# A change to a kernel

A Trainium2 kernel in raw Bass. Each change is traced through the code before it is run; then its result is given, and at the end why.

## The inputs

From the reference program:

~~~python
D_MODEL = 1024
BATCH = 1
SEQ = 256
DEPTH = 2
GRID_W = 64
CTX_LEN = 256
RMS_EPS = 1e-6
ROPE_BASE = 10000.0
FNET_GROUPS = 4
FNET_GROUP_DIM = 64
FNET_WIDTH = FNET_GROUPS * FNET_GROUP_DIM
NA_HEADS = 12
NA_HEAD_DIM = 64
NA_WIDTH = NA_HEADS * NA_HEAD_DIM
NA_KH = 8
NA_KW = 16
NA_KEYW = 2 * NA_KW
NA_NCB = GRID_W // NA_KW
AB_IN = FNET_WIDTH + 3 * NA_WIDTH
AB_OUT = FNET_WIDTH + NA_WIDTH
RET_HEADS = 4
RET_DK = D_MODEL // RET_HEADS
RET_DV = 2 * RET_DK
RET_QK = RET_HEADS * RET_DK
RET_V = RET_HEADS * RET_DV
RET_IN = 2 * RET_QK + 2 * RET_V
RET_CHUNK = 128
N_EXPERTS = 16
N_GROUPS = 4
EXPERTS_PER_GROUP = N_EXPERTS // N_GROUPS
TOP_K = 2
D_EXPERT = D_MODEL // 2
DEPTH_2 = 1
EPS = 1e-6
ATTN_GROUPS = ((128, 1), (512, 4), (2048, 16))
N_GROUPS_2 = 3
HEADS_PER_GROUP = 8
HEAD_DIM = 64
ATTN_WIDTH = HEADS_PER_GROUP * HEAD_DIM
N_ATTN_HEADS = N_GROUPS_2 * HEADS_PER_GROUP
ATTN_QKV_COLS = N_GROUPS_2 * 3 * ATTN_WIDTH
NUM_BUCKETS = 32
REL_MAX_DISTANCE = 1024
def setup_inputs(seed=0):
    out = dict(first_inputs(seed))
    for name, value in second_inputs(seed + 1).items():
        if name != "x":
            out[name + "_2"] = value
    return out
def setup_inputs(seed=0):
    import zlib
    import numpy as np
    out = dict(_drawn_inputs(seed))
    spreads = {}
    factors = {'na_rpb': 8.0,
     'norm_w_2': 3.946,
     'q_norm_w_2': 8.0,
     'k_norm_w_2': 8.0,
     'rel_bias_2': 3.478,
     'lb_fwd_2': 3.077,
     'lb_bwd_2': 3.207,
     'hg_norm_w_2': 8.0}
    for name, (base, spread) in spreads.items():
        noise = np.random.default_rng([zlib.crc32(name.encode()), seed]).standard_normal(out[name].shape)
        drawn = base * np.exp(spread * noise) if base else spread * noise
        out[name] = jnp.asarray(drawn.astype(out[name].dtype))
    for name, factor in factors.items():
        out[name] = (out[name] * factor).astype(out[name].dtype)
    return out
~~~

## The kernel

This version passes the check below. Parts that the changes do not touch are left out, as marked.

~~~python
from contextlib import ExitStack
import numpy as np
import concourse.bass as bass
from concourse import mybir
F32 = mybir.dt.float32
ALU = mybir.AluOpType
ACT = mybir.ActivationFunctionType
AX = mybir.AxisListType
P = 128
D = 1024
KT = D // P
SEQ = 256
T = 2 * SEQ
CTX, LAT = slice(0, SEQ), slice(SEQ, T)
SLOTS = 3
BLK = 4096
BIG = 1e30
EPS = 1e-6
GRID_W = 64
ROWS = SEQ // GRID_W
NA_H = 12
NA_KH, NA_KW = 8, 16
RPB_W = 2 * NA_KW - 1
RPB_HEAD = (2 * NA_KH - 1) * RPB_W
HD = 64
RET_H = 4
EXPERTS = 16
AT_H = 8
AT_G = 3
GROUPS = ((128, 1), (512, 4), (2048, 16))
BUCKETS = 32
HG = 8
CH = 32
NCH = SEQ // CH
B_ADA = 0
B_MIX = B_ADA + 24
B_MIXO = B_MIX + 5
B_MOE0 = B_MIXO + 2
B_RET = B_MOE0 + 48
B_RETO = B_RET + 12
B_MOE1 = B_RETO + 4
B_Z1 = B_MOE1 + 48
B_IB = B_Z1 + 12
B_Z2 = B_IB + 2
B_V2 = B_Z2 + 7
B_PA = B_V2 + 3
B_PB = B_PA + 1
B_WO = B_PB + 2
N_BLK = B_WO + 2
def columns(*parts):
    at, out = 0, {}
    for name, n in parts:
        out[name] = slice(at, at + n)
        at += n
    return out, at
CST, CST_N = columns(("ident", P), ("ones", P), ("ones64", P), ("flip", P), ("flip64", P), ("tie", 16))
CA, CA_N = columns(("dft64", 2 * P), ("cos", 2 * SEQ), ("msin", 2 * SEQ), ("keep8", GRID_W), ("shut8", GRID_W))
CB, CB_N = columns(("rcos", SEQ), ("rsin", SEQ), ("ctx_f", 2 * SEQ), ("ctx_b", 2 * SEQ), ("lat_f", 2 * SEQ),
                   ("lat_b", 2 * SEQ), ("twice", 2 * SEQ))
CC, CC_N = columns(("runs", SEQ), ("mask_f", P), ("mask_b", P), ("onehot", 511), ("shut8", 511))
SM, SM_N = columns(("c2", 2 * KT), ("ada_b", 96), ("norm_g", 4 * KT), ("final_g", KT), ("norm_w2", KT),
# ... lines 62 to 69 left out
def constants():
    f = np.float32
    i128 = np.arange(P)
    cst = np.zeros((P, CST_N), f)
# ... lines 74 to 76 left out
    cst[:, CST["ones64"]] = same64
    cst[:, CST["flip"]] = np.eye(P)[::-1]
    cst[:, CST["flip64"]] = same64 * (i128[:, None] % HD + i128[None] % HD == HD - 1)
    cst[:, CST["tie"]] = (np.arange(4)[None, :] < np.arange(4)[:, None]).reshape(1, 16)
    ca = np.zeros((P, CA_N), f)
    w64 = 2 * np.pi * np.outer(np.arange(64), np.arange(64)) / 64
    same = (i128[:, None] // 64 == i128[None] // 64)
    ca[:, CA["dft64"]] = np.concatenate([np.tile(np.cos(w64), (2, 2)) * same, np.tile(np.sin(w64), (2, 2)) * same], 1)
# ... lines 85 to 116 left out
    sel = np.zeros((EXPERTS, EXPERTS, P), f)
    sel[np.arange(EXPERTS), np.arange(EXPERTS)] = 1
    return dict(cst=cst, ca=ca, cb=cb, cc=cc, sel=sel.reshape(EXPERTS, EXPERTS * P))
def build(nc, w_all, h0, smalls, rpb, cst_d, ca_d, cb_d, cc_d, sel_d, toep_d, out_d, dbg=None):
    ctx = ExitStack()
    with ctx:
        def sb(name, cols):
            return ctx.enter_context(nc.sbuf_tensor(name, [P, cols], F32))
        def sem(name):
            return ctx.enter_context(nc.semaphore(name))
        ps = ctx.enter_context(nc.psum_tensor("ps", [P, 8, 512], F32))
        ring = sb("ring", SLOTS * BLK)
        hT = sb("hT", KT * T)[:, :].rearrange("p (k t) -> p k t", k=KT)
        XT = sb("XT", KT * T)[:, :].rearrange("p (k t) -> p k t", k=KT)
        cst = sb("cst", CST_N)
        sm = sb("sm", SM_N)
        c2s = sb("c2s", 2 * KT)
        modc = sb("modc", 2 * 96)[:, :].rearrange("p (l m s) -> p l m s", l=2, s=2)
# ... lines 135 to 138 left out
        tick = ctx.enter_context(nc.sbuf_tensor("tick", [P, 32], mybir.dt.bfloat16))
        arena = sb("arena", 30400)
        def area(at, cols):
            assert at + cols <= 30400
            return arena[:, at:at + cols]
        ident = cst[:, CST["ident"]]
        ones = cst[:, CST["ones"]]
        ones64 = cst[:, CST["ones64"]]
        flip, flip64 = cst[:, CST["flip"]], cst[:, CST["flip64"]]
# ... lines 148 to 158 left out
        silu_b = area(12288, 1024).rearrange("p (b t) -> p b t", b=2)
        gated = area(13312, 1024).rearrange("p (b t) -> p b t", b=2)
        hid = area(14336, 2048).rearrange("p (m t) -> p m t", m=4)
        sel = area(16384, 2048).rearrange("p (e m) -> p e m", e=EXPERTS)
        rt = area(18432, 1024)
        gateT = area(19456, 512)
        qR = area(0, 2048).rearrange("p (h ab t) -> p h ab t", h=4, ab=2)
        kR = area(2048, 4096).rearrange("p (h ab t) -> p h ab t", h=4, ab=2)
        vR = area(6144, 8192).rearrange("p (t c) -> p t c", t=4)
        gR = area(14336, 4096).rearrange("p (m t) -> p m t", m=16)
# ... lines 169 to 197 left out
        probsT2 = area(0, 768).rearrange("p (k q) -> p k q", k=6)
        ir2 = area(768, 1024).rearrange("p (b t) -> p b t", b=2)
        stat2 = area(1792, 64)
        ld_cst, ld_sm, ld_h, ld_rpb, ld_ca, ld_cb, ld_cc, ld_sel = map(sem, (
            "ld_cst", "ld_sm", "ld_h", "ld_rpb", "ld_ca", "ld_cb", "ld_cc", "ld_sel"))
        ld_bias2 = [sem(f"ld_bias2{j}") for j in range(2)]
        w_full = [sem(f"w_full{j}") for j in range(SLOTS)]
# ... lines 205 to 207 left out
        res_done = sem("res_done")
        dve_step, act_step = sem("dve_step"), sem("act_step")
# ... lines 210 to 215 left out
        rt_mm, rt_sig, gate_ready, gT_mm, gT_ev, gb_mm, gb_ev = map(sem, (
            "rt_mm", "rt_sig", "gate_ready", "gT_mm", "gT_ev", "gb_mm", "gb_ev"))
        up1, up3, silu_rdy, gated_rdy, hid_rdy, dn_mm, dn_free = map(sem, (
            "up1", "up3", "silu_rdy", "gated_rdy", "hid_rdy", "dn_mm", "dn_free"))
        rp_mm, rp_ev, rope_done, lg_ready, dk_arg, dk_exp, dk_rdy, rs_mm, rs_rdy, ro_mm, ro_ev, rn_mm, rn_std, rn_rdy = \
            map(sem, ("rp_mm", "rp_ev", "rope_done", "lg_ready", "dk_arg", "dk_exp", "dk_rdy", "rs_mm", "rs_rdy",
                      "ro_mm", "ro_ev", "rn_mm", "rn_std", "rn_rdy"))
        y_mm, y_ev = sem("y_mm"), sem("y_ev")
# ... lines 224 to 234 left out
        def slot(n, pattern=None, **kw):
            s = ring[:, (n % SLOTS) * BLK:(n % SLOTS + 1) * BLK]
            return s.rearrange(pattern, **kw) if pattern else s
        NORM_COLS = [(0, T), (0, T), (0, T), (SEQ, T), (SEQ, T), (SEQ, T)]
        NA_UNITS = [(seg, h, q) for seg in (1, 0) for h in range(NA_H) for q in range(2)]
        AT_UNITS = [(h, q) for h in range(AT_H) for q in range(2)]
        def na_q(seg, q):
            return slice(seg * SEQ + q * P, seg * SEQ + (q + 1) * P)
        def half(h):
            return slice(HD * (h % 2), HD * (h % 2) + HD)
        block = ctx.enter_context(nc.Block())
        @block.sync
        def _(sp):
            sp.dma_start(sm[:, :], smalls).then_inc(ld_sm, 16)
            for j in range(SLOTS):
                sp.dma_start(slot(j), w_all[j]).then_inc(w_full[j], 16)
                if j == 0:
                    sp.dma_start(cst[:, :], cst_d).then_inc(ld_cst, 16)
                    sp.dma_start(hT, h0).then_inc(ld_h, 16)
            with sp.Fori(0, (N_BLK - SLOTS) // SLOTS) as i:
                for j in range(SLOTS):
                    sp.wait_ge(w_free, i * SLOTS + j + 1)
                    sp.dma_start(slot(j), w_all[i * SLOTS + SLOTS + j]).then_inc(w_full[j], 16)
            for n in range(N_BLK - (N_BLK - SLOTS) % SLOTS, N_BLK):
                sp.wait_ge(w_free, n - SLOTS + 1)
                sp.dma_start(slot(n), w_all[n]).then_inc(w_full[n % SLOTS], 16)
            sp.wait_ge(yo_ev, KT)
            sp.dma_start(out_d, XT[:, :, LAT]).then_inc(out_done, 16)
            sp.wait_ge(out_done, 16)
        @block.gpsimd
        def _(pool):
            pool.dma_start(ca, ca_d).then_inc(ld_ca, 16)
            for layer in range(2):
                pool.wait_ge(res_done, 2 * layer + 1)
                pool.dma_start(sel[0:EXPERTS], sel_d).then_inc(ld_sel, 16)
                pool.wait_ge(res_done, 2 * layer + 2)
                if layer == 0:
                    pool.dma_start(cb, cb_d).then_inc(ld_cb, 16)
            pool.dma_start(cc, cc_d).then_inc(ld_cc, 16)
            pool.wait_ge(tz_rdy, 1)
            pool.dma_start(toep_d, toep[0:24, :]).then_inc(tz_st, 16)
            pool.wait_ge(tz_st, 16)
            pool.wait_ge(hg_done, HG)
            for h in range(AT_H):
                if h >= 2:
                    pool.wait_ge(at_s, 2 * (h - 1))
                for q in range(2):
                    pool.dma_start(bias2[:, h % 2, q], bass.AP(
                        tensor=toep_d.tensor, offset=h * 512 + P - P * q,
                        ap=[[1, P], [AT_H * 512, AT_G], [1, SEQ]])).then_inc(ld_bias2[h % 2], 16)
        @block.tensor
        def _(pe):
            def arrive(n):
                pe.wait_ge(w_full[n % SLOTS], 16 * (n // SLOTS + 1))
            def chain(out, pairs):
                for i, (a, b) in enumerate(pairs):
                    last = nc.tensor.matmul(out, a, b, start=(i == 0), stop=(i == len(pairs) - 1))
                return last
            def release():
                nc.tensor.matmul(ps[0:32, 7, 0:2], tick[:, 0:32], tick[:, 0:2], start=True, stop=True).then_inc(w_free, 1)
            def norm(i):
                a, b = NORM_COLS[i]
                for k in range(KT):
                    pe.wait_ge(nm_sq, KT * i + k + 1)
                    last = nc.tensor.matmul(ps[:, 7, 0:b - a], ones, XT[:, k, a:b], start=(k == 0), stop=(k == KT - 1))
                last.then_inc(nm_ms, 1)
            def router(layer):
                tts = range(4) if layer == 0 else range(2)
                t0 = 0 if layer == 0 else SEQ
                w = sm[:, SM["router_w"]].rearrange("p (k e) -> p k e", k=KT)
                for tt in tts:
                    last = chain(ps[:, 0, tt * 16:tt * 16 + 16],
                                 [(XT[:, k, t0 + tt * P:t0 + (tt + 1) * P], w[:, k]) for k in range(KT)])
                last.then_inc(rt_mm, 1)
                pe.wait_ge(gate_ready, layer + 1)
                for tt in tts:
                    last = nc.tensor.matmul(ps[0:16, 1, tt * P:(tt + 1) * P], rt[:, tt * 16:tt * 16 + 16], ident,
                                            start=True, stop=True)
                last.then_inc(gT_mm, 1)
                pe.wait_ge(gT_ev, layer + 1)
                pe.wait_ge(ld_sel, 16 * (layer + 1))
                n = len(tts) * P
                for e in range(EXPERTS):
                    if e >= 4:
                        pe.wait_ge(gb_ev, EXPERTS * layer + e - 3)
                    nc.tensor.matmul(ps[:, 2 + e % 4, 0:n], sel[0:EXPERTS, e], gateT[0:EXPERTS, 0:n],
                                     start=True, stop=True).then_inc(gb_mm, 1)
                pe.wait_ge(gb_ev, EXPERTS * (layer + 1))
            def experts(layer):
                base = B_MOE0 if layer == 0 else B_MOE1
                t0, n = (0, T) if layer == 0 else (SEQ, SEQ)
                pe.sem_inc(hid_rdy, 2)
# ... lines 327 to 331 left out
                def arrive_e(e, n):
                    pe.wait_ge(w_full[n % SLOTS], e * 16 + 16 * (n // SLOTS + 1))
# ... lines 334 to 441 left out
            norm(1)
            pe.wait_ge(nm_x, 2 * KT)
            router(0)
            experts(0)
            norm(2)
            pe.wait_ge(nm_x, 3 * KT)
            unit = 0
# ... lines 449 to 494 left out
            norm(3)
            pe.wait_ge(nm_x, 4 * KT)
            router(1)
            experts(1)
            norm(4)
            norm(5)
            pe.wait_ge(nm_tmp, 6 * KT)
# ... lines 502 to 642 left out
        def _(act):
            def norm_in(i):
                a, b = NORM_COLS[i]
                if i == 0:
                    act.wait_ge(ld_h, 16)
                elif i < 5:
                    act.wait_ge(res_done, i)
                else:
                    act.wait_ge(nm_tmp, 5 * KT)
                for k in range(KT):
                    nc.scalar.activation(XT[:, k, a:b], hT[:, k, a:b], ACT.Square).then_inc(nm_sq, 1)
                act.wait_ge(nm_ms, i + 1)
                nc.scalar.activation(inv_rms[:, 0:b - a], ps[:, 7, 0:b - a], ACT.Sqrt, bias=eps_col, scale=1.0 / D).then_inc(nm_std, 1)
            def norm_out(i):
                a, b = NORM_COLS[i]
                act.wait_ge(mod_ready, i // 2 + 1)
                for k in range(KT):
                    act.wait_ge(nm_tmp, KT * i + k + 1)
                    for seg in range(a // SEQ, 2):
                        part = XT[:, k, seg * SEQ:(seg + 1) * SEQ]
                        last = nc.scalar.activation(part, part, ACT.Identity, scale=gains[:, i, k, seg:seg + 1],
                                                    bias=modc[:, i // 2, 24 * (i % 2) + k, seg:seg + 1])
                    last.then_inc(nm_x, 1)
            def router(layer):
                nt = 4 if layer == 0 else 2
                act.wait_ge(rt_mm, layer + 1)
                nc.scalar.activation(rt[:, 64:64 + 16 * nt], ps[:, 0, 0:16 * nt], ACT.Sigmoid).then_inc(rt_sig, 1)
                act.wait_ge(gT_mm, layer + 1)
                nc.scalar.activation(gateT[0:EXPERTS, 0:nt * P], ps[0:EXPERTS, 1, 0:nt * P], ACT.Copy).then_inc(gT_ev, 1)
                for e in range(EXPERTS):
                    act.wait_ge(gb_mm, EXPERTS * layer + e + 1)
                    nc.scalar.activation(Gt[:, e, 0:nt * P], ps[:, 2 + e % 4, 0:nt * P], ACT.Copy).then_inc(gb_ev, 1)
            def experts(layer):
                n = T if layer == 0 else SEQ
                with act.Fori(0, EXPERTS) as e:
                    for m in range(4):
                        act.wait_ge(up1, e * 4 + (4 * EXPERTS * layer + m + 1))
                        nc.scalar.activation(silu_b[:, m % 2, 0:n], ps[:, 2 * (m % 2), 0:n], ACT.Silu).then_inc(silu_rdy, 1)
            for r in range(ROWS):
# ... lines 682 to 707 left out
            for i in range(len(NA_UNITS) + 2):
# ... lines 709 to 723 left out
                if i >= 2:
# ... lines 725 to 727 left out
                    nc.scalar.activation(XT[half(h), 2 + h // 2, na_q(seg, q)], ps[half(h), 5 + u % 2, 0:P],
                                         ACT.Copy).then_inc(na_ev, 1)
            norm_in(1)
            norm_out(1)
            router(0)
            experts(0)
            norm_in(2)
            norm_out(2)
            nc.scalar.activation(dec_t[:, 0:8], sm[:, SM["decay"]], ACT.Exp).then_inc(lg_ready, 1)
# ... lines 737 to 771 left out
            norm_in(3)
            norm_out(3)
            router(1)
            experts(1)
            norm_in(4)
            norm_in(5)
            act.wait_ge(lb_s, 1)
# ... lines 779 to 839 left out
        def _(dve):
            steps = [0]
            def link(ins):
                steps[0] += 1
                ins.then_inc(dve_step, 1)
                dve.wait_ge(dve_step, steps[0])
            def norm(i):
                a, b = NORM_COLS[i]
                r = inv_rms[:, 0:b - a]
                dve.wait_ge(nm_std, i + 1)
                link(nc.vector.reciprocal(r, r))
                for k in range(KT):
                    if i < 4:
                        nc.vector.tensor_tensor(XT[:, k, a:b], hT[:, k, a:b], r, ALU.mult).then_inc(nm_tmp, 1)
                    else:
                        g = sm[:, SM["final_g" if i == 4 else "norm_w2"]][:, k:k + 1]
                        nc.vector.scalar_tensor_tensor((hT if i == 4 else XT)[:, k, a:b], hT[:, k, a:b], g, r,
                                                       ALU.mult, ALU.mult).then_inc(nm_tmp, 1)
            def rank(src, out, q):
                bj = src.unsqueeze(2).broadcast_to([P, q, 4, 4])
                bi = src.unsqueeze(3).broadcast_to([P, q, 4, 4])
                gt = rt[:, 192:192 + 16 * q].rearrange("p (q i j) -> p q i j", q=q, i=4)
                eq = rt[:, 448:448 + 16 * q].rearrange("p (q i j) -> p q i j", q=q, i=4)
                tie = cst[:, CST["tie"]].unsqueeze(1).broadcast_to([P, q, 16])
                nc.vector.tensor_tensor(gt, bj, bi, ALU.is_gt)
                link(nc.vector.tensor_tensor(eq, bj, bi, ALU.is_equal))
                eqf = rt[:, 448:448 + 16 * q].rearrange("p (q x) -> p q x", q=q)
                link(nc.vector.tensor_tensor(eqf, eqf, tie, ALU.mult))
                link(nc.vector.tensor_tensor(eqf, eqf, rt[:, 192:192 + 16 * q].rearrange("p (q x) -> p q x", q=q), ALU.add))
                link(nc.vector.tensor_reduce(out, eq, AX.X, ALU.add))
            def router(layer):
                nt = 4 if layer == 0 else 2
                q = 4 * nt
                scores = rt[:, 64:64 + 16 * nt]
                biased = rt[:, 128:128 + 16 * nt]
                rk = rt[:, 704:704 + 4 * q]
                gs, grk, den = rt[:, 768:768 + q], rt[:, 800:800 + q], rt[:, 832:832 + nt]
                val = rt[:, 896:896 + 4 * q]
                v3 = lambda x: x.rearrange("p (q j) -> p q j", j=4)
                dve.wait_ge(rt_sig, layer + 1)
                link(nc.vector.tensor_tensor(biased.rearrange("p (t e) -> p t e", t=nt), scores.rearrange("p (t e) -> p t e", t=nt),
                                             sm[:, SM["router_b"]].unsqueeze(1).broadcast_to([P, nt, 16]), ALU.add))
                rank(v3(biased), v3(rk), q)
                link(nc.vector.tensor_scalar(rk, rk, 1.5, None, ALU.is_lt))
                link(nc.vector.tensor_tensor(val, rk, biased, ALU.mult))
                link(nc.vector.tensor_reduce(gs, v3(val), AX.X, ALU.add))
                rank(v3(gs), v3(grk), nt)
                link(nc.vector.tensor_scalar(grk, grk, 0.5, None, ALU.is_lt))
                link(nc.vector.tensor_tensor(v3(rk), v3(rk), grk.unsqueeze(2).broadcast_to([P, q, 4]), ALU.mult))
                link(nc.vector.tensor_tensor(val, rk, scores, ALU.mult))
                link(nc.vector.tensor_reduce(den, val.rearrange("p (t e) -> p t e", t=nt), AX.X, ALU.add))
                link(nc.vector.reciprocal(den, den))
                nc.vector.tensor_tensor(rt[:, 0:16 * nt].rearrange("p (t e) -> p t e", t=nt), val.rearrange("p (t e) -> p t e", t=nt),
                                        den.unsqueeze(2).broadcast_to([P, nt, 16]), ALU.mult).then_inc(gate_ready, 1)
            def experts(layer):
                t0, n = (0, T) if layer == 0 else (SEQ, SEQ)
                u0, d0 = 4 * EXPERTS * layer, 8 * EXPERTS * layer
                dc = (8 * EXPERTS + 2) * layer + 2
                for k in range(KT):
                    last = nc.vector.memset(acc[:, k, 0:n], 0.0)
                link(last)
                dve.wait_ge(gb_ev, EXPERTS * (layer + 1))
                with dve.Fori(0, EXPERTS) as e:
                    for m in range(4):
                        dve.wait_ge(up3, e * 4 + (u0 + m + 1))
                        nc.vector.tensor_tensor(gated[:, m % 2, 0:n], ps[:, 2 * (m % 2) + 1, 0:n],
                                                Gt[:, bass.ds(e, 1), 0:n].rearrange("p e t -> p (e t)"), ALU.mult).then_inc(gated_rdy, 1)
                        dve.wait_ge(gated_rdy, e * 4 + (u0 + m + 1))
                        dve.wait_ge(silu_rdy, e * 4 + (u0 + m + 1))
                        nc.vector.tensor_tensor(hid[:, m, 0:n], gated[:, m % 2, 0:n], silu_b[:, m % 2, 0:n],
                                                ALU.mult).then_inc(hid_rdy, 1)
                    for m in range(8):
                        dve.wait_ge(dn_mm, e * 8 + (d0 + m + 1))
                        nc.vector.tensor_tensor(acc[:, m, 0:n], acc[:, m, 0:n], ps[:, 4 + m % 2, 0:n], ALU.add).then_inc(dn_free, 1)
                dve.wait_ge(dn_free, dc + 8 * EXPERTS)
                for m in range(KT):
                    for seg in range(t0 // SEQ, 2):
                        part = hT[:, m, seg * SEQ:(seg + 1) * SEQ]
                        last = nc.vector.scalar_tensor_tensor(part, acc[:, m, seg * SEQ - t0:(seg + 1) * SEQ - t0],
                                                              modc[:, layer, 40 + m, seg:seg + 1], part, ALU.mult, ALU.add)
                last.then_inc(res_done, 1)
# ... lines 921 to 939 left out
                        gains[:, n], modc[:, layer, 24 * j + 8:24 * j + 16], 1.0,
                        sm[:, SM["norm_g"]][:, KT * n:KT * (n + 1)].unsqueeze(2).broadcast_to([P, KT, 2]), ALU.add, ALU.mult)
                last.then_inc(mod_ready, 1)
            dve.wait_ge(ld_h, 16)
            norm(0)
            for i in range(len(NA_UNITS) + 1):
                if i < len(NA_UNITS):
# ... lines 947 to 959 left out
            for m in range(8):
                dve.wait_ge(mo_mm, m + 1)
                for seg in range(2):
                    part = hT[:, m, seg * SEQ:(seg + 1) * SEQ]
                    last = nc.vector.scalar_tensor_tensor(part, ps[:, m % 4, seg * SEQ:(seg + 1) * SEQ],
                                                          modc[:, 0, 16 + m, seg:seg + 1], part, ALU.mult, ALU.add)
                last.then_inc(mo_ev if m < 7 else res_done, 1)
            norm(1)
            router(0)
            experts(0)
            norm(2)
            dve.wait_ge(lg_ready, 1)
            nc.vector.tensor_scalar(dec_t[:, 8:16], dec_t[:, 0:8], -1.0, 1.0, ALU.mult, ALU.add).then_inc(lg_ready, 1)
            dve.wait_ge(lg_ready, 3)
            link(nc.vector.tensor_scalar(dec_t[:, 24:32], dec_t[:, 8:16], -1.0, 1.0, ALU.mult, ALU.add))
# ... lines 975 to 1017 left out
            for m in range(8):
                dve.wait_ge(y_mm, m + 1)
                nc.vector.scalar_tensor_tensor(hT[:, m, LAT], ps[:, m % 4, 0:SEQ], modc[:, 1, 16 + m, 1:2], hT[:, m, LAT],
                                               ALU.mult, ALU.add).then_inc(y_ev if m < 7 else res_done, 1)
            norm(3)
            router(1)
            experts(1)
            norm(4)
            dve.wait_ge(nm_tmp, 5 * KT)
            norm(5)
# ... lines 1028 to 1066 left out
            def gla_keys(h):
                for d in range(2):
                    if h:
                        dve.wait_ge(K_used, 2 * (h - 1) + d + 1)
                    K = zf[:, d]
# ... lines 1072 to 1086 left out
            for h in range(HG):
# ... lines 1088 to 1092 left out
                F, B = ps[:, 2 * (h % 2)], ps[:, 2 * (h % 2) + 1]
# ... lines 1094 to 1145 left out
def columns_of(v):
    return np.ascontiguousarray(v.reshape(-1, P).T)
# ... lines 1148 to 1151 left out
def kernel(**inputs):
# ... lines 1153 to 1156 left out
    for layer in range(2):
# ... lines 1158 to 1161 left out
        w1 = a["moe_w1"][layer].reshape(EXPERTS, KT, P, 512).transpose(0, 2, 1, 3).reshape(EXPERTS, P, BLK)
        w3 = a["moe_w3"][layer].reshape(EXPERTS, KT, P, 512).transpose(0, 2, 1, 3).reshape(EXPERTS, P, BLK)
        w2 = a["moe_w2"][layer].reshape(EXPERTS, 4, P, D).transpose(0, 2, 1, 3).reshape(EXPERTS, P, BLK)
# ... lines 1165 to 1172 left out
    w2 = weight_blocks(a["w_in_2"][0], D, 512)
# ... lines 1174 to 1178 left out
    w_all = np.concatenate(blocks)
    h0 = np.concatenate([a["ctx"][0], a["x"][0]]).T.reshape(KT, P, T).transpose(1, 0, 2)
# ... lines 1181 to 1185 left out
    smalls = np.concatenate([
# ... lines 1187 to 1189 left out
        rows(a["ret_decay"]), np.tile(a["q_norm_w_2"][0].T, (2, 1)), np.tile(a["k_norm_w_2"][0].T, (2, 1)), lb,
# ... lines 1191 to 1195 left out
    nc = bacc.Bacc("TRN2", target_bir_lowering=False, num_devices=1)
    args = {k: nc.dram_tensor(k, v.shape, F32, kind="ExternalInput").ap() for k, v in arrays.items()}
    args["toep_d"] = nc.dram_tensor("toep_d", (24, 512), F32, kind="Internal").ap()
    args["out_d"] = nc.dram_tensor("out_d", (P, KT, SEQ), F32, kind="ExternalOutput").ap()
    build(nc, **args)
    r = run(nc, [arrays], core_ids=[0])
    return r.results[0]["out_d"].transpose(1, 0, 2).reshape(D, SEQ).T[None]
~~~

## The check

Each version is built for the chip and then run in the instruction-level simulator with its race detector on. The run must end, and the outputs must be finite and agree with the reference within bounds. A version can fail by a data race, a semaphore race, a deadlock, NaN or inf, wrong values, a read of memory that it has not written, or a refusal by the build. The simulator fills memory that was never written with NaN and refuses most reads of bytes that still belong to an earlier tile. The race detector takes semaphore waits and drains, with what follows from them, as order. Queue order serves between TensorE's matmuls and transposes, except in the row-tile case below; on another engine it does not order a compute instruction's write after an earlier compute instruction's read, whatever the distance. It also counts as data races, when nothing orders them, two engines on one PSUM bank and 32-partition quadrant, reads included; two matmuls from different row tiles of one tiling mode into one bank and quadrant; and two Pool instructions in which different Q7 cores both read or both write the same 16 partitions, the cores being counted from each operand's start partition. A wait on an engine's compute instruction covers its earlier compute instructions. Most reads of SBUF or PSUM bytes last written under another tensor's name are refused, padding included.

## Change 1, to the kernel above

~~~diff
--- before.py
+++ after.py
@@ -3,6 +3,9 @@
 import concourse.bass as bass
 from concourse import mybir
 F32 = mybir.dt.float32
+BF16 = mybir.dt.bfloat16
+I32 = mybir.dt.int32
+U32 = mybir.dt.uint32
 ALU = mybir.AluOpType
 ACT = mybir.ActivationFunctionType
 AX = mybir.AxisListType
@@ -53,7 +56,7 @@
         out[name] = slice(at, at + n)
         at += n
     return out, at
-CST, CST_N = columns(("ident", P), ("ones", P), ("ones64", P), ("flip", P), ("flip64", P), ("tie", 16))
+CST, CST_N = columns(("ident", P), ("ones", P), ("ones64", P), ("flip", P), ("flip64", P), ("tri", P), ("iota", P), ("tie", 16), ("tok", 8), ("row1", 16))
 CA, CA_N = columns(("dft64", 2 * P), ("cos", 2 * SEQ), ("msin", 2 * SEQ), ("keep8", GRID_W), ("shut8", GRID_W))
 CB, CB_N = columns(("rcos", SEQ), ("rsin", SEQ), ("ctx_f", 2 * SEQ), ("ctx_b", 2 * SEQ), ("lat_f", 2 * SEQ),
                    ("lat_b", 2 * SEQ), ("twice", 2 * SEQ))
@@ -77,6 +80,10 @@
     cst[:, CST["ones64"]] = same64
     cst[:, CST["flip"]] = np.eye(P)[::-1]
     cst[:, CST["flip64"]] = same64 * (i128[:, None] % HD + i128[None] % HD == HD - 1)
+    cst[:, CST["tri"]] = i128[:, None] < i128[None]
+    cst[:, CST["iota"]] = i128[None]
+    cst[:, CST["tok"]] = np.stack([np.tile(i128[:, None], (1, 4)), np.tile(np.arange(4)[None], (P, 1))], -1).reshape(P, 8)
+    cst[:, CST["row1"]] = P * np.arange(EXPERTS)[None] + 1
     cst[:, CST["tie"]] = (np.arange(4)[None, :] < np.arange(4)[:, None]).reshape(1, 16)
     ca = np.zeros((P, CA_N), f)
     w64 = 2 * np.pi * np.outer(np.arange(64), np.arange(64)) / 64
@@ -117,7 +124,7 @@
     sel = np.zeros((EXPERTS, EXPERTS, P), f)
     sel[np.arange(EXPERTS), np.arange(EXPERTS)] = 1
     return dict(cst=cst, ca=ca, cb=cb, cc=cc, sel=sel.reshape(EXPERTS, EXPERTS * P))
-def build(nc, w_all, h0, smalls, rpb, cst_d, ca_d, cb_d, cc_d, sel_d, toep_d, out_d, dbg=None):
+def build(nc, w_all, h0, smalls, rpb, cst_d, ca_d, cb_d, cc_d, sel_d, toep_d, xtok_d, y_d, out_d):
     ctx = ExitStack()
     with ctx:
         def sb(name, cols):
@@ -159,9 +166,19 @@
         silu_b = area(12288, 1024).rearrange("p (b t) -> p b t", b=2)
         gated = area(13312, 1024).rearrange("p (b t) -> p b t", b=2)
         hid = area(14336, 2048).rearrange("p (m t) -> p m t", m=4)
-        sel = area(16384, 2048).rearrange("p (e m) -> p e m", e=EXPERTS)
+        sel = area(21504, 2048).rearrange("p (e m) -> p e m", e=EXPERTS)
         rt = area(18432, 1024)
         gateT = area(19456, 512)
+        xtok = area(0, 4096).rearrange("p (t c) -> p t c", t=4)
+        slots = area(4096, 4096).bitcast(BF16).rearrange("p (t e s) -> p t e s", t=4, e=EXPERTS)
+        xg = area(8192, 2048).rearrange("p (b c) -> p b c", b=2)
+        xeT = area(10240, 2048).rearrange("p (b k s) -> p b k s", b=2, k=KT)
+        es = area(12288, 1024).rearrange("p (b f) -> p b f", b=2)
+        eh = area(13312, 1024).rearrange("p (b f) -> p b f", b=2)
+        ehT = area(14336, 1024).rearrange("p (b k s) -> p b k s", b=2, k=4)
+        ey = area(15360, 2048).rearrange("p (b c) -> p b c", b=2)
+        cg = area(0, 8192).rearrange("p (w t c) -> p w t c", w=2, t=4)
+        rt2 = area(19968, 512)
         qR = area(0, 2048).rearrange("p (h ab t) -> p h ab t", h=4, ab=2)
         kR = area(2048, 4096).rearrange("p (h ab t) -> p h ab t", h=4, ab=2)
         vR = area(6144, 8192).rearrange("p (t c) -> p t c", t=4)
@@ -198,6 +215,10 @@
         probsT2 = area(0, 768).rearrange("p (k q) -> p k q", k=6)
         ir2 = area(768, 1024).rearrange("p (b t) -> p b t", b=2)
         stat2 = area(1792, 64)
+        slot_tok = ctx.enter_context(nc.sbuf_tensor("slot_tok", [P, EXPERTS], I32))
+        tok_row = ctx.enter_context(nc.sbuf_tensor("tok_row", [P, 8], I32))
+        fullest = ctx.enter_context(nc.sbuf_tensor("fullest", [P, 1], I32))
+        tok_bf = ctx.enter_context(nc.sbuf_tensor("tok_bf", [P, 8], BF16))
         ld_cst, ld_sm, ld_h, ld_rpb, ld_ca, ld_cb, ld_cc, ld_sel = map(sem, (
             "ld_cst", "ld_sm", "ld_h", "ld_rpb", "ld_ca", "ld_cb", "ld_cc", "ld_sel"))
         ld_bias2 = [sem(f"ld_bias2{j}") for j in range(2)]
@@ -217,6 +238,13 @@
             "rt_mm", "rt_sig", "gate_ready", "gT_mm", "gT_ev", "gb_mm", "gb_ev"))
         up1, up3, silu_rdy, gated_rdy, hid_rdy, dn_mm, dn_free = map(sem, (
             "up1", "up3", "silu_rdy", "gated_rdy", "hid_rdy", "dn_mm", "dn_free"))
+        xt_mm, xt_ev, x_st, sel_rdy, pos_mm, full_rdy, slots_rdy, ix_mm, ix_rdy = map(sem, (
+            "xt_mm", "xt_ev", "x_st", "sel_rdy", "pos_mm", "full_rdy", "slots_rdy", "ix_mm", "ix_rdy"))
+        f_x, f_xa, f_xd, f_u1, f_u3, f_s, f_h, f_ht, f_he, f_d, f_ya, f_yd, f_cmb, f_cT = map(sem, (
+            "f_x", "f_xa", "f_xd", "f_u1", "f_u3", "f_s", "f_h", "f_ht", "f_he", "f_d", "f_ya", "f_yd", "f_cmb", "f_cT"))
+        f_c = sem("f_c")
+        xg_ld, y_st = ([sem(f"{n}{j}") for j in range(2)] for n in ("xg_ld", "y_st"))
+        c_ld = sem("c_ld")
         rp_mm, rp_ev, rope_done, lg_ready, dk_arg, dk_exp, dk_rdy, rs_mm, rs_rdy, ro_mm, ro_ev, rn_mm, rn_std, rn_rdy = \
             map(sem, ("rp_mm", "rp_ev", "rope_done", "lg_ready", "dk_arg", "dk_exp", "dk_rdy", "rs_mm", "rs_rdy",
                       "ro_mm", "ro_ev", "rn_mm", "rn_std", "rn_rdy"))
@@ -242,6 +270,13 @@
             return slice(seg * SEQ + q * P, seg * SEQ + (q + 1) * P)
         def half(h):
             return slice(HD * (h % 2), HD * (h % 2) + HD)
+        def by_load(eng, layer, routed, dense):
+            eng.wait_ge(full_rdy, layer + 1)
+            load = eng.value_load(fullest[0:1, 0:1], min_val=0, max_val=T)
+            with eng.If(load < P + 1):
+                routed(layer)
+            with eng.Else():
+                dense(layer)
         block = ctx.enter_context(nc.Block())
         @block.sync
         def _(sp):
@@ -263,10 +298,30 @@
             sp.wait_ge(out_done, 16)
         @block.gpsimd
         def _(pool):
+            def gather(layer):
+                nt = 4 if layer == 0 else 2
+                pool.wait_ge(ix_rdy, layer + 1)
+                pool.wait_ge(x_st, 64 if layer == 0 else 96)
+                for e in range(EXPERTS):
+                    if e >= 2:
+                        pool.wait_ge(f_x, EXPERTS * layer + e - 1)
+                    pool.indirect_dma_start(xg[:, e % 2], None, xtok_d, bass.IndirectOffsetOnAxis(
+                        ap=slot_tok[:, e:e + 1].bitcast(U32), axis=0)).then_inc(xg_ld[e % 2], 16)
+                for j in range(2):
+                    pool.wait_ge(y_st[j], 128 * (layer + 1))
+                for t in range(nt):
+                    for w in range(2):
+                        pool.indirect_dma_start(cg[:, w, t], None, y_d, bass.IndirectOffsetOnAxis(
+                            ap=tok_row[:, 4 * w + t:4 * w + t + 1].bitcast(U32), axis=0)).then_inc(c_ld, 16)
+            def ungather(layer):
+                for j in range(2):
+                    pool.sem_inc(xg_ld[j], 128)
+                pool.sem_inc(c_ld, 128 if layer == 0 else 64)
             pool.dma_start(ca, ca_d).then_inc(ld_ca, 16)
             for layer in range(2):
                 pool.wait_ge(res_done, 2 * layer + 1)
                 pool.dma_start(sel[0:EXPERTS], sel_d).then_inc(ld_sel, 16)
+                by_load(pool, layer, gather, ungather)
                 pool.wait_ge(res_done, 2 * layer + 2)
                 if layer == 0:
                     pool.dma_start(cb, cb_d).then_inc(ld_cb, 16)
@@ -306,6 +361,21 @@
                     last = chain(ps[:, 0, tt * 16:tt * 16 + 16],
                                  [(XT[:, k, t0 + tt * P:t0 + (tt + 1) * P], w[:, k]) for k in range(KT)])
                 last.then_inc(rt_mm, 1)
+                for tt in tts:
+                    if tt >= 2:
+                        pe.wait_ge(xt_ev, 4 * layer + tt - 1)
+                    for k in range(KT):
+                        last = nc.tensor.transpose(ps[:, 1 + 2 * (tt % 2) + k // 4, (k % 4) * P:(k % 4 + 1) * P],
+                                                   XT[:, k, t0 + tt * P:t0 + (tt + 1) * P], ident)
+                    last.then_inc(xt_mm, 1)
+                pe.wait_ge(sel_rdy, layer + 1)
+                chosen = lambda tt: rt[:, 704 + tt * 16:720 + tt * 16]
+                for tt in tts:
+                    chain(ps[:, 5, tt * 16:tt * 16 + 16],
+                          [(ones, chosen(j)) for j in range(tt)] + [(cst[:, CST["tri"]], chosen(tt))])
+                chain(ps[:, 5, 64:80], [(ones, chosen(j)) for j in tts]).then_inc(pos_mm, 1)
+            def spread_gates(layer):
+                tts = range(4) if layer == 0 else range(2)
                 pe.wait_ge(gate_ready, layer + 1)
                 for tt in tts:
                     last = nc.tensor.matmul(ps[0:16, 1, tt * P:(tt + 1) * P], rt[:, tt * 16:tt * 16 + 16], ident,
@@ -320,6 +390,76 @@
                     nc.tensor.matmul(ps[:, 2 + e % 4, 0:n], sel[0:EXPERTS, e], gateT[0:EXPERTS, 0:n],
                                      start=True, stop=True).then_inc(gb_mm, 1)
                 pe.wait_ge(gb_ev, EXPERTS * (layer + 1))
+            def routed(layer):
+                for s_, n in ((up1, 64), (up3, 64), (hid_rdy, 2), (dn_free, 2), (dn_mm, 128), (gT_mm, 1), (gb_mm, 16)):
+                    pe.sem_inc(s_, n)
+                nt = 4 if layer == 0 else 2
+                c = EXPERTS * layer
+                base = B_MOE0 if layer == 0 else B_MOE1
+                pe.wait_ge(slots_rdy, layer + 1)
+                for e in range(EXPERTS):
+                    last = chain(ps[:, 6, 2 * e:2 * e + 2],
+                                 [(slots[:, t, e], tok_bf[:, 2 * t:2 * t + 2]) for t in range(nt)])
+                last.then_inc(ix_mm, 1)
+                w1, w3 = (slot(base + j, "p (k m) -> p k m", k=KT) for j in range(2))
+                w2 = slot(base + 2, "p (k m) -> p k m", k=4)
+                def arrive_e(e, n):
+                    pe.wait_ge(w_full[n % SLOTS], e * 16 + 16 * (n // SLOTS + 1))
+                def turn_rows(e, j, half_e, first):
+                    pe.wait_ge(xg_ld[j], half_e * 16 + (16 + 128 * layer))
+                    if not first:
+                        pe.wait_ge(f_xa, e + c)
+                        pe.wait_ge(f_xd, e + c)
+                    for k in range(KT):
+                        last = nc.tensor.transpose(ps[:, k // 4, (k % 4) * P:(k % 4 + 1) * P],
+                                                   xg[:, j, k * P:(k + 1) * P], ident)
+                    last.then_inc(f_x, 1)
+                def turn(e, j, first, last_e, half_e):
+                    some = not (first and j == 0)
+                    pe.wait_ge(f_xa, e + (c + 1))
+                    pe.wait_ge(f_xd, e + (c + 1))
+                    for n, w, bank, free, done in ((0, w1, 2, f_s, f_u1), (1, w3, 3, f_h, f_u3)):
+                        arrive_e(e, base + n)
+                        if some:
+                            pe.wait_ge(free, e + c)
+                        chain(ps[:, bank, :], [(xeT[:, j, k], w[:, k]) for k in range(KT)]).then_inc(done, 1)
+                        release()
+                    if not last_e:
+                        turn_rows(e + 1, 1 - j, half_e + j, False)
+                    pe.wait_ge(f_h, e + (c + 1))
+                    if some:
+                        pe.wait_ge(f_he, e + c)
+                    for k in range(4):
+                        last = nc.tensor.transpose(ps[:, 4, k * P:(k + 1) * P], eh[:, j, k * P:(k + 1) * P], ident)
+                    last.then_inc(f_ht, 1)
+                    arrive_e(e, base + 2)
+                    pe.wait_ge(f_he, e + (c + 1))
+                    for n, free in ((0, f_ya), (1, f_yd)):
+                        if some:
+                            pe.wait_ge(free, e + c)
+                        chain(ps[:, 5 + n, :], [(ehT[:, j, k], w2[:, k, n * 512:(n + 1) * 512]) for k in range(4)]).then_inc(f_d, 1)
+                    release()
+                turn_rows(0, 0, 0, layer == 0)
+                for j in range(2):
+                    turn(j, j, True, False, 0)
+                with pe.Fori(1, EXPERTS // 2 - 1) as i:
+                    for j in range(2):
+                        turn(i * 2 + j, j, False, False, i)
+                for j in range(2):
+                    turn(EXPERTS - 2 + j, j, False, j == 1, EXPERTS // 2 - 1)
+                for m in range(KT):
+                    if m >= 2:
+                        pe.wait_ge(f_cT, KT * layer + m - 1)
+                    for t in range(nt):
+                        if m == 0:
+                            pe.wait_ge(f_cmb, 4 * layer + t + 1)
+                        last = nc.tensor.transpose(ps[:, m % 2, t * P:(t + 1) * P], cg[:, 0, t, m * P:(m + 1) * P], ident)
+                    last.then_inc(f_c, 1)
+            def dense(layer):
+                for s_, n in ((f_x, 16), (f_u1, 16), (f_u3, 16), (f_ht, 16), (f_d, 32), (ix_mm, 1), (f_c, 8)):
+                    pe.sem_inc(s_, n)
+                spread_gates(layer)
+                experts(layer)
             def experts(layer):
                 base = B_MOE0 if layer == 0 else B_MOE1
                 t0, n = (0, T) if layer == 0 else (SEQ, SEQ)
@@ -442,7 +582,7 @@
             norm(1)
             pe.wait_ge(nm_x, 2 * KT)
             router(0)
-            experts(0)
+            by_load(pe, 0, routed, dense)
             norm(2)
             pe.wait_ge(nm_x, 3 * KT)
             unit = 0
@@ -495,7 +635,7 @@
             norm(3)
             pe.wait_ge(nm_x, 4 * KT)
             router(1)
-            experts(1)
+            by_load(pe, 1, routed, dense)
             norm(4)
             norm(5)
             pe.wait_ge(nm_tmp, 6 * KT)
@@ -667,11 +807,49 @@
                 nt = 4 if layer == 0 else 2
                 act.wait_ge(rt_mm, layer + 1)
                 nc.scalar.activation(rt[:, 64:64 + 16 * nt], ps[:, 0, 0:16 * nt], ACT.Sigmoid).then_inc(rt_sig, 1)
+                for tt in range(nt):
+                    act.wait_ge(xt_mm, 4 * layer + tt + 1)
+                    nc.scalar.activation(xtok[:, tt], ps[:, 1 + 2 * (tt % 2):3 + 2 * (tt % 2), :].rearrange("p b c -> p (b c)"),
+                                         ACT.Copy).then_inc(xt_ev, 1)
+                    act.wait_ge(xt_ev, 4 * layer + tt + 1)
+                    act.dma_start(xtok_d[tt * P:(tt + 1) * P], xtok[:, tt]).then_inc(x_st, 16)
+            def routed(layer):
+                for s_, n in ((silu_rdy, 64), (gT_ev, 1), (gb_ev, 16)):
+                    act.sem_inc(s_, n)
+                c = EXPERTS * layer
+                def copy_rows(e, j):
+                    act.wait_ge(f_x, e + (c + 1))
+                    nc.scalar.activation(xeT[:, j, 0:4], ps[:, 0, :].rearrange("p (k s) -> p k s", k=4), ACT.Copy).then_inc(f_xa, 1)
+                def turn(e, j, first, last_e, half_e):
+                    act.wait_ge(f_u1, e + (c + 1))
+                    nc.scalar.activation(es[:, j], ps[:, 2, :], ACT.Silu).then_inc(f_s, 1)
+                    if not last_e:
+                        copy_rows(e + 1, 1 - j)
+                    act.wait_ge(f_d, e * 2 + (2 * c + 1))
+                    if not first:
+                        act.wait_ge(y_st[j], half_e * 16 + 128 * layer)
+                    nc.scalar.activation(ey[:, j, 0:512], ps[:, 5, :], ACT.Copy).then_inc(f_ya, 1)
+                    act.wait_ge(f_ya, e + (c + 1))
+                    act.wait_ge(f_yd, e + (c + 1))
+                    act.dma_start(y_d[bass.ds(e * P, P)], ey[:, j]).then_inc(y_st[j], 16)
+                copy_rows(0, 0)
+                for j in range(2):
+                    turn(j, j, True, False, 0)
+                with act.Fori(1, EXPERTS // 2 - 1) as i:
+                    for j in range(2):
+                        turn(i * 2 + j, j, False, False, i)
+                for j in range(2):
+                    turn(EXPERTS - 2 + j, j, False, j == 1, EXPERTS // 2 - 1)
+            def dense(layer):
+                for s_, n in ((f_xa, 16), (f_s, 16), (f_ya, 16), (y_st[0], 128), (y_st[1], 128)):
+                    act.sem_inc(s_, n)
+                nt = 4 if layer == 0 else 2
                 act.wait_ge(gT_mm, layer + 1)
                 nc.scalar.activation(gateT[0:EXPERTS, 0:nt * P], ps[0:EXPERTS, 1, 0:nt * P], ACT.Copy).then_inc(gT_ev, 1)
                 for e in range(EXPERTS):
                     act.wait_ge(gb_mm, EXPERTS * layer + e + 1)
                     nc.scalar.activation(Gt[:, e, 0:nt * P], ps[:, 2 + e % 4, 0:nt * P], ACT.Copy).then_inc(gb_ev, 1)
+                experts(layer)
             def experts(layer):
                 n = T if layer == 0 else SEQ
                 with act.Fori(0, EXPERTS) as e:
@@ -730,7 +908,7 @@
             norm_in(1)
             norm_out(1)
             router(0)
-            experts(0)
+            by_load(act, 0, routed, dense)
             norm_in(2)
             norm_out(2)
             nc.scalar.activation(dec_t[:, 0:8], sm[:, SM["decay"]], ACT.Exp).then_inc(lg_ready, 1)
@@ -772,7 +950,7 @@
             norm_in(3)
             norm_out(3)
             router(1)
-            experts(1)
+            by_load(act, 1, routed, dense)
             norm_in(4)
             norm_in(5)
             act.wait_ge(lb_s, 1)
@@ -885,12 +1063,94 @@
                 link(nc.vector.tensor_reduce(gs, v3(val), AX.X, ALU.add))
                 rank(v3(gs), v3(grk), nt)
                 link(nc.vector.tensor_scalar(grk, grk, 0.5, None, ALU.is_lt))
-                link(nc.vector.tensor_tensor(v3(rk), v3(rk), grk.unsqueeze(2).broadcast_to([P, q, 4]), ALU.mult))
+                nc.vector.tensor_tensor(v3(rk), v3(rk), grk.unsqueeze(2).broadcast_to([P, q, 4]), ALU.mult).then_inc(sel_rdy, 1)
+                dve.wait_ge(sel_rdy, layer + 1)
                 link(nc.vector.tensor_tensor(val, rk, scores, ALU.mult))
                 link(nc.vector.tensor_reduce(den, val.rearrange("p (t e) -> p t e", t=nt), AX.X, ALU.add))
                 link(nc.vector.reciprocal(den, den))
                 nc.vector.tensor_tensor(rt[:, 0:16 * nt].rearrange("p (t e) -> p t e", t=nt), val.rearrange("p (t e) -> p t e", t=nt),
                                         den.unsqueeze(2).broadcast_to([P, nt, 16]), ALU.mult).then_inc(gate_ready, 1)
+                dve.wait_ge(pos_mm, layer + 1)
+                link(nc.vector.tensor_reduce(rt2[:, 448:449], ps[:, 5, 64:80], AX.X, ALU.max))
+                nc.vector.tensor_copy(fullest[:, :], rt2[:, 448:449]).then_inc(full_rdy, 1)
+            def routed(layer):
+                for s_, n in ((gated_rdy, 64), (hid_rdy, 64), (dn_free, 128)):
+                    dve.sem_inc(s_, n)
+                nt = 4 if layer == 0 else 2
+                c = EXPERTS * layer
+                te = lambda x: x.rearrange("p (t e) -> p t e", t=nt)
+                n16 = 16 * nt
+                chosen, gates = rt[:, 704:704 + n16], rt[:, 0:n16]
+                at, val, top = rt2[:, 0:n16], rt2[:, 64:64 + n16], rt2[:, 128:128 + n16]
+                tmp, tmp2 = rt2[:, 192:192 + n16], rt2[:, 256:256 + n16]
+                rmax, rsum, gmax, gmin = (rt2[:, 320 + 8 * j:320 + 8 * j + nt] for j in range(4))
+                link(nc.vector.scalar_tensor_tensor(at, ps[:, 5, 0:n16], 1.0, chosen, ALU.add, ALU.mult))
+                link(nc.vector.tensor_scalar(at, at, -1.0, None, ALU.add))
+                iota = cst[:, CST["iota"]].unsqueeze(1).broadcast_to([P, EXPERTS, P])
+                for t in range(nt):
+                    last = nc.vector.tensor_tensor(slots[:, t], iota, at[:, 16 * t:16 * t + 16].unsqueeze(2).broadcast_to([P, EXPERTS, P]),
+                                                   ALU.is_equal)
+                last.then_inc(slots_rdy, 1)
+                link(nc.vector.tensor_tensor(te(tmp), te(ps[:, 5, 0:n16]), cst[:, CST["row1"]].unsqueeze(1).broadcast_to([P, nt, 16]), ALU.add))
+                link(nc.vector.tensor_tensor(val, tmp, chosen, ALU.mult))
+                nc.vector.tensor_reduce(rsum, te(val), AX.X, ALU.add)
+                link(nc.vector.tensor_reduce(rmax, te(val), AX.X, ALU.max))
+                nc.vector.tensor_scalar(tok_row[:, 0:nt], rmax, -1.0, None, ALU.add)
+                link(nc.vector.tensor_tensor(te(top), te(val), rmax.unsqueeze(2).broadcast_to([P, nt, 16]), ALU.is_equal))
+                link(nc.vector.tensor_tensor(rsum, rsum, rmax, ALU.subtract))
+                nc.vector.tensor_scalar(tok_row[:, 4:4 + nt], rsum, -1.0, None, ALU.add)
+                link(nc.vector.tensor_tensor(tmp, top, gates, ALU.mult))
+                link(nc.vector.tensor_tensor(tmp2, gates, tmp, ALU.subtract))
+                nc.vector.tensor_reduce(gmax, te(tmp), AX.X, ALU.add)
+                link(nc.vector.tensor_reduce(gmin, te(tmp2), AX.X, ALU.add))
+                dve.wait_ge(ix_mm, layer + 1)
+                pair = ps[:, 6, 0:32].rearrange("p (e h) -> p e h", h=2)
+                link(nc.vector.tensor_copy(rt2[:, 384:416].rearrange("p (e h) -> p e h", h=2), pair))
+                pair = rt2[:, 384:416].rearrange("p (e h) -> p e h", h=2)
+                nc.vector.scalar_tensor_tensor(slot_tok[:, :], pair[:, :, 1], float(P), pair[:, :, 0], ALU.mult,
+                                               ALU.add).then_inc(ix_rdy, 1)
+                def copy_rows(e, j):
+                    dve.wait_ge(f_x, e + (c + 1))
+                    nc.vector.tensor_copy(xeT[:, j, 4:8], ps[:, 1, :].rearrange("p (k s) -> p k s", k=4)).then_inc(f_xd, 1)
+                def turn(e, j, first, last_e, half_e):
+                    dve.wait_ge(f_u3, e + (c + 1))
+                    dve.wait_ge(f_s, e + (c + 1))
+                    nc.vector.tensor_tensor(eh[:, j], es[:, j], ps[:, 3, :], ALU.mult).then_inc(f_h, 1)
+                    if not last_e:
+                        copy_rows(e + 1, 1 - j)
+                    dve.wait_ge(f_ht, e + (c + 1))
+                    nc.vector.tensor_copy(ehT[:, j], ps[:, 4, :].rearrange("p (k s) -> p k s", k=4)).then_inc(f_he, 1)
+                    dve.wait_ge(f_d, e * 2 + (2 * c + 2))
+                    if not first:
+                        dve.wait_ge(y_st[j], half_e * 16 + 128 * layer)
+                    nc.vector.tensor_copy(ey[:, j, 512:1024], ps[:, 6, :]).then_inc(f_yd, 1)
+                copy_rows(0, 0)
+                for j in range(2):
+                    turn(j, j, True, False, 0)
+                with dve.Fori(1, EXPERTS // 2 - 1) as i:
+                    for j in range(2):
+                        turn(i * 2 + j, j, False, False, i)
+                for j in range(2):
+                    turn(EXPERTS - 2 + j, j, False, j == 1, EXPERTS // 2 - 1)
+                dve.wait_ge(c_ld, 128 if layer == 0 else 192)
+                for t in range(nt):
+                    link(nc.vector.tensor_scalar(cg[:, 0, t], cg[:, 0, t], gmax[:, t:t + 1], None, ALU.mult))
+                    nc.vector.scalar_tensor_tensor(cg[:, 0, t], cg[:, 1, t], gmin[:, t:t + 1], cg[:, 0, t], ALU.mult,
+                                                   ALU.add).then_inc(f_cmb, 1)
+                t0 = 0 if layer == 0 else SEQ
+                for m in range(KT):
+                    dve.wait_ge(f_c, KT * layer + m + 1)
+                    for seg in range(t0 // SEQ, 2):
+                        part = hT[:, m, seg * SEQ:(seg + 1) * SEQ]
+                        last = nc.vector.scalar_tensor_tensor(part, ps[:, m % 2, seg * SEQ - t0:(seg + 1) * SEQ - t0],
+                                                              modc[:, layer, 40 + m, seg:seg + 1], part, ALU.mult, ALU.add)
+                    last.then_inc(f_cT if m < KT - 1 else res_done, 1)
+                dve.sem_inc(f_cT, 1)
+            def dense(layer):
+                for s_, n in ((f_xd, 16), (f_h, 16), (f_he, 16), (f_yd, 16), (f_cT, 8), (f_cmb, 4 if layer == 0 else 2),
+                              (ix_rdy, 1), (slots_rdy, 1)):
+                    dve.sem_inc(s_, n)
+                experts(layer)
             def experts(layer):
                 t0, n = (0, T) if layer == 0 else (SEQ, SEQ)
                 u0, d0 = 4 * EXPERTS * layer, 8 * EXPERTS * layer
@@ -940,6 +1200,8 @@
                         gains[:, n], modc[:, layer, 24 * j + 8:24 * j + 16], 1.0,
                         sm[:, SM["norm_g"]][:, KT * n:KT * (n + 1)].unsqueeze(2).broadcast_to([P, KT, 2]), ALU.add, ALU.mult)
                 last.then_inc(mod_ready, 1)
+            dve.wait_ge(ld_cst, 16)
+            nc.vector.tensor_copy(tok_bf[:, :], cst[:, CST["tok"]])
             dve.wait_ge(ld_h, 16)
             norm(0)
             for i in range(len(NA_UNITS) + 1):
@@ -966,7 +1228,7 @@
                 last.then_inc(mo_ev if m < 7 else res_done, 1)
             norm(1)
             router(0)
-            experts(0)
+            by_load(dve, 0, routed, dense)
             norm(2)
             dve.wait_ge(lg_ready, 1)
             nc.vector.tensor_scalar(dec_t[:, 8:16], dec_t[:, 0:8], -1.0, 1.0, ALU.mult, ALU.add).then_inc(lg_ready, 1)
@@ -1021,7 +1283,7 @@
                                                ALU.mult, ALU.add).then_inc(y_ev if m < 7 else res_done, 1)
             norm(3)
             router(1)
-            experts(1)
+            by_load(dve, 1, routed, dense)
             norm(4)
             dve.wait_ge(nm_tmp, 5 * KT)
             norm(5)
@@ -1196,6 +1458,8 @@
     nc = bacc.Bacc("TRN2", target_bir_lowering=False, num_devices=1)
     args = {k: nc.dram_tensor(k, v.shape, F32, kind="ExternalInput").ap() for k, v in arrays.items()}
     args["toep_d"] = nc.dram_tensor("toep_d", (24, 512), F32, kind="Internal").ap()
+    args["xtok_d"] = nc.dram_tensor("xtok_d", (T, D), F32, kind="Internal").ap()
+    args["y_d"] = nc.dram_tensor("y_d", (EXPERTS * P, D), F32, kind="Internal").ap()
     args["out_d"] = nc.dram_tensor("out_d", (P, KT, SEQ), F32, kind="ExternalOutput").ap()
     build(nc, **args)
     r = run(nc, [arrays], core_ids=[0])
~~~

### Trace

1. The hunks in order.
 - dtypes; `CST` gains `tri`, `iota`, `tok`, `row1` (656 to 936 columns).
 - `sel` moves from arena 16384 to 21504. New views are `xtok`, `slots`, `xg`, `xeT`, `es`, `eh`, `ehT`, `ey`, `cg`, `rt2`; new tensors are `slot_tok`, `tok_row`, `fullest`, `tok_bf`.
 - New semaphores; `by_load` chooses `routed` or `dense` at run time.
 - Pool: `gather`/`ungather`. PE: transposes in banks 1-4, counts in bank 5, `spread_gates` split out, `routed`, `dense`.
 - ACT: `xtok` stores, `routed`, `dense`. DVE: `sel_rdy`, `fullest`, `routed`, `dense`, `tok_bf`.
 - DRAM: `xtok_d` [512,1024], `y_d` [2048,1024].

2. Is the positional count right? `tri[k,m]` is k<m, so bank 5 columns tt*16.. hold the chosen tokens before m in the tile plus those of earlier tiles. Columns 64:80 hold totals. Each chain ends before the next starts, so a later start, which clears bits but not data, does no harm. `(pos+1)*chosen-1` is -1 for an unchosen token and matches no `iota` value. Position and row arithmetic is right.

3. Does the slot table hold good indices? `tok` gives (p, t), exact in bf16, and the DVE forms 128*t+p. Empty slots give row 0, which is written. `row1` is 128e+1, so `rmax-1` and `rsum-rmax-1` are the two rows of `y_d`, and all 2048 rows are written by 16 stores of 128. Bank 6 is copied to SBUF before `scalar_tensor_tensor`, so no instruction reads two PSUM tensors.

4. Is a DVE read left without a wait? `gates` is written with `gate_ready`, which the DVE never waits for. The later linked `tensor_reduce` into `rt2[:, 448:449]` waits for a later DVE instruction, which covers it. `fullest` is waited through `full_rdy`. `tok_row` and `rsum` are covered by the following links and `ix_rdy`.

5. Router banks. tt=0 uses banks 1,2; tt=1 uses 3,4; tt=2 waits `xt_ev` >= 1, tt=3 waits >= 2. In layer 1 nt=2, so no wait is needed. ACT reads 1:3 or 3:5 after `xt_mm`. Bank 5 is read only by the DVE after `pos_mm`. `x_st` reaches 64, then 96, as the Pool waits.

6. Expert loop, layer 0. e=0: `xg_ld[0]` >= 16, banks 0,1, then `f_xa`, `f_xd` >= 1. Banks 2 and 3 are free, since their ACT reads precede `x_st`, which the gather waits for. Bank 6 was read before `ix_rdy`, hence before `xg_ld`. e=5 (half_e=2, j=1): w1 waits `f_s` >= 5, w3 waits `f_h` >= 5, bank 4 waits `f_he` >= 5, and `ey[:,1]` waits `y_st[1]` >= 32, which is two stores. e=15: `y_st[1]` >= 112, seven stores, and no `turn_rows` follows.

7. SBUF reuse in the loop. `xg` for e=2 waits `f_x` >= 1. `xeT[:,1-j]` is rewritten after `f_x` of e+1, and the PE issued its reads by e-1 earlier; the wait covers them. `es[:,j]` is rewritten after `f_u1` of e+2, which follows the PE's wait on `f_h`. `ehT[:,j]` is rewritten after `f_ht` of e+2. These close.

8. Weight ring. base is 31, so w1, w3, w2 sit in slots 1, 2, 0. Waits `e*16 + 16*(n//3+1)` step by one block per expert, and each of the three reads has one `release()`, 48 in all. No stall here.

9. Combine. The gather into `cg` overwrites `xtok` and `slots`; the Pool has waited `x_st` and `ix_rdy`. `c_ld` reaches 8*16=128, then 192. PE m>=2 waits `f_cT` >= m-1. The DVE's trailing `sem_inc(f_cT, 1)` comes after its m=7 wait on `f_c`, itself after the PE's wait for 6. It cannot release that wait early.

10. Balance across branches. Routed adds `up1` 64, `hid_rdy` 2+64, `dn_free` 2+128, `dn_mm` 128, matching 64, 66, 130, 128. Dense adds `f_d` 32, `y_st` 128 each, `f_cT` 8. Layer 1 offsets agree.

11. Which waits left with the moved block? `pe.wait_ge(ld_sel, 16 * (layer + 1))` sat in `router` and ran always. It is now in `spread_gates`, called only by `dense`. The Pool still issues `pool.dma_start(sel[0:EXPERTS], sel_d).then_inc(ld_sel, 16)` in both layers, before `by_load`. So on the routed branch does anything wait for that load? `gather` waits `ix_rdy`, `x_st`, `f_x`, `y_st`; none follows from `ld_sel`. Its consumers wait `xg_ld` and `c_ld`, counts of other DMAs.

12. What touches those bytes later? The layer-1 load writes the same `sel[0:EXPERTS]` (arena 21504..23552, 16 partitions) after `res_done` >= 3. On the routed branch `res_done` comes from the combine and the retention residual, neither derived from a wait on `ld_sel`. The Trainium skill's DMA page says two DMAs through one engine are not ordered; the completion semaphore is the order an author has. So on the routed branch no wait on `ld_sel` stands between the two writes. Later arena views may share the bytes too; their lines are left out.

13. Which branch runs? Layer 0 has 512 tokens with two choices each over 16 experts, average 64, limit 128; layer 1 averages 32. Routed is likely, though the draw is not printed. On `dense`, `xtok` (0..4096) is still being stored with no wait on `x_st` before the `acc` memset; where `acc` lies is left out.

14. Space and legality. Ring 49152, `hT`+`XT` 32768, arena 121600, `cst` 3744 bytes give 207264; `sm` and others are partly unseen, so the total against about 212,800 cannot be formed. Growth is about 1.2 KiB. Operands seen are legal: bf16 by bf16 matmul, no Pool access to PSUM, transposes fp32 into fp32.

15. Weighing. The routed pipeline is closed by its counts. The one open place is the `sel` load that lost its waiter on the routed branch, with a second overlapping load in layer 1. If the detector takes later waited DMAs of the Pool queue as covering it, the version passes; by the page's wording the order an author has is the completion semaphore, which the routed branch does not wait for. The forecast is a data race, with moderate confidence.

Verdict before the run: it fails with a data race (chance of passing: 45 in 100).

### Result

The version deadlocked.

~~~text
DeadlockException: Deadlock detected!
simulate(): machine quiescent with 29 timeline(s) still parked — deadlock:
  core 0 I-215: parked on SemWait { wait: SyncWait { sync_type: semaphore, id: 122, ant_name: Some("res_done"), wait_mode: sem_ge_imm, wait_value: Some(3), wait_reg: None }, receive_overhead_ns: 8 }
  core 0 I-2432: parked on SemWait { wait: SyncWait { sync_type: semaphore, id: 121, ant_name: Some("nm_x"), wait_mode: sem_ge_imm, wait_value: Some(24), wait_reg: None }, receive_overhead_ns: 12 }
  core 0 I-5952: parked on SemWait { wait: SyncWait { sync_type: semaphore, id: 120, ant_name: Some("nm_tmp"), wait_mode: sem_ge_imm, wait_value: Some(17), wait_reg: None }, receive_overhead_ns: 8 }
[cut]
~~~

## Trying a fix

The Pool parks on `res_done` >= 3, so layer 0's combine ended. The PE waits `nm_x` >= 24 and the ACT `nm_tmp` >= 17 = 8*2+1, both of norm 2. The DVE's row is cut, but the step before its 17th `nm_tmp` is `link(nc.vector.reciprocal(r, r))`. `link` counts `steps[0]` while the code is built, and both arms of `by_load` are built: `routed` has 11+nt links and `dense` one, its memset. The routed arm ran, so `dve_step` stays one below the wait. The dense arm would park at its own link, 15 or 13 short. Each arm must supply the other's links: `routed` after its last link, `dense` before its first. The wait on `ld_sel` was likewise left to `dense` alone (steps 11 and 12); the PE's `routed` regains it.

~~~diff
--- before.py
+++ after.py
@@ -398,4 +398,5 @@
                 base = B_MOE0 if layer == 0 else B_MOE1
                 pe.wait_ge(slots_rdy, layer + 1)
+                pe.wait_ge(ld_sel, 16 * (layer + 1))
                 for e in range(EXPERTS):
                     last = chain(ps[:, 6, 2 * e:2 * e + 2],
@@ -1147,7 +1148,8 @@
                     last.then_inc(f_cT if m < KT - 1 else res_done, 1)
                 dve.sem_inc(f_cT, 1)
+                dve.sem_inc(dve_step, 1)
             def dense(layer):
                 for s_, n in ((f_xd, 16), (f_h, 16), (f_he, 16), (f_yd, 16), (f_cT, 8), (f_cmb, 4 if layer == 0 else 2),
-                              (ix_rdy, 1), (slots_rdy, 1)):
+                              (ix_rdy, 1), (slots_rdy, 1), (dve_step, 15 if layer == 0 else 13)):
                     dve.sem_inc(s_, n)
                 experts(layer)
~~~

Either arm now leaves `dve_step` at the built count. The additions stand where every earlier link has been waited for, so none releases a link early. The PE's wait puts each `sel` load before that layer's last `res_done`, hence before the next load. Layer 1 and everything after it have not run yet; a race there, or arena bytes shared with a left-out view, is the remaining risk. The printed layer 1 counts agree, which favours passing. Chance of passing: 77 in 100.

The patched version passed the check.

The run confirms the count repair on the branches that it took, layer 0's being the routed one; the patched version was not run on a chip. It is a cure. The PE's `ld_sel` wait was not tested alone, and it makes `routed` wait for a table that it never reads. The 15 and 13 were counted by hand and fit only the present links. On `dense`, no `x_st` wait precedes the `acc` memsets.

## Why change 1 failed

A `wait_ge` passes only on increments that are really made, whereas a Python counter advances for each body that is built. That follows from the code's own `link`. Before the change `experts` ran on every path, so the built count and the executed count were one number. A chip would hang too; the Trainium skill's hang page lists unsatisfiable semaphore waits as a cause.

The trace in hindsight. Step 10, "Balance across branches", stopped short. The counts that it lists hold, but it never asked about `dve_step`, whose expected value is Python state in `steps`. Step 4 used "the following links" as cover without counting them; its order claim still holds. The printed `link`, the calls in `routed`, the `link(last)` in `experts`, and `by_load` building both bodies were enough.

Steps 11, 12 and 15 ranked the unwaited `sel` load first. Step 15's "The routed pipeline is closed by its counts" was false, and so was its claim that the `sel` load is the one open place. On the routed branch of change 1 no wait on `ld_sel` stands between the two loads. The failing run parked the Pool before the second load, and the patched version has the wait.

Step 13's question about `xtok` stores and the `acc` memset on the dense branch was sound and stays open, since the patched version adds no wait there. It is not the reported fault.

To carry over. When a change puts code under a run-time branch, check every build-time counter used for waits, same-engine ones included: both bodies advance it, but only one body's increments happen.
